# A change to a kernel

A Trainium2 kernel in raw Bass. Each change is traced through the code before it is run; then its result is given, and at the end why.

## The inputs

From the reference program:

~~~python
D_MODEL = 1024
BATCH = 1
SEQ = 256
DEPTH = 2
DEC_BATCH = 8
DEC_SEQ = 1
PAST_LEN = 256
PAGE_SIZE = 128
N_HEADS = 16
HEAD_DIM = D_MODEL // N_HEADS
MOBA_BLOCK = 256
MOBA_TOPK = 3
QUERY_CHUNK = 64
CONV_WIDTH = 31
D_FF = 2816
N_EXPERTS = 8
MOE_TOPK = 2
D_FF_EXPERT = 3584
EXPERT_GROUP = 128
N_ATTN_LAYERS = (DEPTH + 1) // 2
N_CONV_LAYERS = DEPTH // 2
LN_EPS = 1e-5
DEEPNORM_ALPHA = (2 * DEPTH) ** 0.25
DEEPNORM_BETA = (8 * DEPTH) ** -0.25
kernel_name = 'moba_conformer_moe_decoder_step'
~~~

The reference program's inputs, by name, type and shape:

~~~text
x_prompt: float32 [1, 256, 1024]
x_sample: float32 [8, 1, 1024]
cache_k: float32 [1, 20, 128, 16, 64]
cache_v: float32 [1, 20, 128, 16, 64]
state_conv: float32 [1, 8, 30, 1024]
page_table: int32 [8, 2]
c_prompt: float32 [1, 1024]
c_sample: float32 [8, 1024]
ada_w: float32 [2, 1024, 6144]
ada_b: float32 [2, 6144]
ln_g: float32 [2, 2, 1024]
ln_b: float32 [2, 2, 1024]
attn_w_qkv: float32 [1, 1024, 3072]
attn_w_o: float32 [1, 1024, 1024]
conv_w_pw1: float32 [1, 1024, 2048]
conv_b_pw1: float32 [1, 2048]
conv_w_dw: float32 [1, 31, 1024]
conv_b_dw: float32 [1, 1024]
conv_ln_g: float32 [1, 1024]
conv_ln_b: float32 [1, 1024]
conv_w_pw2: float32 [1, 1024, 1024]
conv_b_pw2: float32 [1, 1024]
ffn_w1: float32 [1, 1024, 2816]
ffn_w3: float32 [1, 1024, 2816]
ffn_w2: float32 [1, 2816, 1024]
moe_w_router: float32 [1, 1024, 8]
moe_b_router: float32 [1, 8]
moe_w1: float32 [1, 8, 1024, 3584]
moe_w3: float32 [1, 8, 1024, 3584]
moe_w2: float32 [1, 8, 3584, 1024]
~~~

## The kernel

This version passes the check below. Parts that the changes do not touch are left out, as marked.

~~~python
from contextlib import ExitStack
import concourse.bass as bass
from concourse import mybir
F32 = mybir.dt.float32
F32R = mybir.dt.float32r
I32 = mybir.dt.int32
U32 = mybir.dt.uint32
ALU = mybir.AluOpType
ACT = mybir.ActivationFunctionType
AX = mybir.AxisListType
P = 128
D = 1024
KC = D // P
TP = 256
NS = 8
T = TP + NS
TILES = ((0, 128), (128, 128), (256, NS))
H, HD = 16, 64
PAST = 256
PAGES = PAST // P
CW = 31
FF = 2816
FM = FF // P
NE = 8
FE = 3584
EJ = FE // 512
# ... lines 27 to 32 stand in the diff
RING = 7
SLOTW = 2048
UNITS = 2
UW = SLOTW // UNITS
SPLITS = 4
# ... lines 38 to 40 left out
PRM_LNG, PRM_LNB, PRM_PW1, PRM_BDW, PRM_CLG, PRM_CLB, PRM_PW2, PRM_DW = 96, 128, 160, 176, 184, 192, 200, 256
# ... lines 42 to 45 left out
ES = len(EXPERT_SLOTS)
EU = ES * UNITS
def last_unit(kind, j):
    return UNITS * (EXPERT_SLOTS.index((kind, j, 1)) + 1) - 1
def build(nc, x_prompt, x_sample, cache_k, cache_v, state_conv, page_table, c_prompt, c_sample,
# ... lines 51 to 55 left out
    with ctx:
        def sb(name, shape, dt=F32, at=ctx):
            return at.enter_context(nc.sbuf_tensor(name, shape, dt))
        sems = {}
        def ev(name):
            if name not in sems:
                sems[name] = ctx.enter_context(nc.semaphore(name))
            return sems[name]
# ... lines 64 to 70 left out
        zT = sb("zT", [P, KC, T])
        prm = sb("prm", [P, 512])
        adaT = sb("adaT", [P, 2, 48, 9])
        ident = sb("ident", [P, P])
        ones = sb("ones", [P, P])
        mean_w = sb("mean_w", [P, P])
        before = sb("before", [P, P])
        iota_slot = sb("iota_slot", [P, P])
# ... lines 79 to 81 left out
        expert_v = sb("expert_v", [P, MORE])
        eps_t = sb("eps_t", [P, 1])
        std = sb("std", [P, T])
        rstd = sb("rstd", [P, T])
# ... lines 86 to 91 stand in the diff
        arena = sb("arena", [P, arena_w], at=pre)
        def carve(start):
            at = [start]
            def take(n, parts=P):
                a = at[0]
                at[0] += n
                assert at[0] <= arena_w, at[0]
                return arena[0:parts, a:a + n]
            return take
        A = carve(0)
# ... lines 102 to 106 left out
        kx_s = A(D)
        scT = A(2 * P).rearrange("p (g r) -> p g r", g=2)
        S_p = A(2 * 384).rearrange("p (i n) -> p i n", i=2)
        P_p = A(2 * 384).rearrange("p (i n) -> p i n", i=2)
        PT_p = A(2 * 384).rearrange("p (i n) -> p i n", i=2)
        dist_p = A(384)
        dist_s = A(PAST)
        arow = A(2 * 512).rearrange("p (i n) -> p i n", i=2)
        e16 = A(16)
        e8 = A(NS)
        e8T = rstd[0:NS, 0:P]
        slope8 = A(H)
        slope8_c = A(1)
        st_p = A(16)
        ss = A(H, NS)
        t16 = A(H)
        s_self = A(8)
        S_s = S_p[:, 0, 0:PAST]
        diag = S_p[:, 1, 0:P]
        P_s = P_p[:, 0, 0:PAST]
        PT_s = PT_p[:, 0, 0:PAST].rearrange("p (g r) -> p g r", g=2)
        PD = std[0:NS, 0:P]
        pv_s = std[:, P:2 * P]
        cT = A(KC * 32).rearrange("p (c n) -> p c n", n=32)
        fold = A(9)
        r_off = 2 * KC * T + 2 * D + D + 2 * D + D + 2 * P + 4 * 384
        rows = arena[:, r_off:r_off + 512].rearrange("p (i n) -> p i n", i=4)
        c_off = 2 * KC * T + 2 * D + D + 2 * D + D + 2 * P
        c_rows = arena[0:9, c_off:c_off + D]
        zflat = zT[:, :, :].rearrange("p c t -> p (c t)")
        q_s = zflat[0:NS, 0:D]
# ... lines 138 to 142 left out
        C = carve(0)
        st_rows = C(2 * D).rearrange("p (i n) -> p i n", i=2)
        _ = C(KC * T - 2 * D)
        up = C(KC * (CW - 1 + TP)).rearrange("p (c t) -> p c t", c=KC)
        us = C(KC * NS * CW).rearrange("p (c n j) -> p c n j", c=KC, n=NS)
        ydw = C(KC * T).rearrange("p (c t) -> p c t", t=T)
# ... lines 149 to 154 stand in the diff
        ffn = ExitStack()
        _below = sb("_below_g", [P, KC * T], at=ffn)
        g_hi_f = sb("g_hi_f", [P, FM, T], F32R, at=ffn)
        g_lo_f = sb("g_lo_f", [P, FM, T], F32R, at=ffn)
        ffn.close()
        moe = ExitStack()
# ... lines 161 to 175 left out
        rank_w = sb("rank_w", [P, 3, ITEMS + 1], at=moe)
        gate_w = sb("gate_w", [P, 3, ITEMS + 1], at=moe)
        rank_c = sb("rank_c", [P, 3], at=moe)
        rank_n = sb("rank_n", [P, 3], at=moe)
        gate_c = sb("gate_c", [P, 3], at=moe)
        more_f = sb("more_f", [P, MORE], at=moe)
        scan = sb("scan", [P, 2, 2 * MORE], at=moe)
        place = sb("place", [P, MORE], at=moe)
        at_place = sb("at_place", [P, MORE + 1, MORE], at=moe)
        at_value = sb("at_value", [P, MORE + 1, MORE], at=moe)
        n_items = sb("n_items", [P, 1], I32, at=moe)
        column_of = sb("column_of", [P, ITEMS + 1], I32, at=moe)
        expert_of = sb("expert_of", [P, ITEMS + 1], I32, at=moe)
        list_f = sb("list_f", [P, 2, ITEMS + 1], at=moe)
        hflat = hT[:, :, :].rearrange("p c t -> p (c t)")
        out_sb = hflat[:, 0:D]
        sel_t = hflat[:, D:D + 384].rearrange("p (i n) -> p i n", i=3)
# ... lines 193 to 197 left out
        def block(name, w, c0, k0=0, kn=KC, split=True):
            src = w[k0 * P:(k0 + kn) * P, c0:c0 + 256].rearrange("(k p) n -> p k n", p=P)
            stream.append((name, [(0, kn * 256, kn, src, None)], "split" if split else "pe"))
        def ada(layer, j):
            for half in range(2):
                block(("ada", layer, j, half), ada_w[layer], j * 512 + half * 256, split=False)
        def pages(name, cache, n, consumer):
            stream.append((name, [(g * D, D, 1, cache, (n, g)) for g in range(PAGES)], consumer))
# ... lines 206 to 213 stand in the diff
            block(("qkv", j), w_qkv, j * 256)
        for (c, k), (layer, j) in zip(filler_at, fillers):
# ... lines 216 to 218 left out
        for n in range(NS):
            pages(("V", n), cache_v[0], n, "pe")
        for j in range(4):
            block(("wo", j), w_o, j * 256)
# ... lines 223 to 228 stand in the diff
        for j in range(4):
            block(("p1", j), conv_w_pw1[0], j * 256)
# ... lines 231 to 251 left out
        def wait_slot(eng, name):
            n = index[name]
            eng.wait_ge(slot_sem[n % RING], loaded[n])
        psum_filled, psum_drained = ev("psum_filled"), ev("psum_drained")
        order = []
# ... lines 257 to 263 stand in the diff
            with eng.Fori(NE, ITEMS) as w:
# ... lines 265 to 270 stand in the diff
            def __call__(self, ins, sem=None, by=1):
# ... lines 272 to 276 left out
            def add(self, sem, by):
                self.settle()
                self.eng.sem_inc(sem, by)
                self.n[id(sem)] = self.n.get(id(sem), 0) + by
            def reach(self, behind):
                self.eng.wait_ge(self.sem, self.n[id(self.sem)] - behind)
            def settle(self):
                for key, sem in self.open.items():
                    self.eng.wait_ge(sem, self.n[key])
                self.open = {}
            def announce(self, name):
                self.settle()
                self.eng.sem_inc(ev(name), 1)
        @block_.tensor
        def _(pe):
            def group(name):
                n = len(order)
                if n >= NBANK:
                    pe.wait_ge(psum_drained, n - NBANK + 1)
                order.append(name)
                where[name] = n
                return banks[:, n % NBANK, :]
            def filled(ins):
                ins.then_inc(psum_filled, 1)
# ... lines 301 to 335 left out
            def ada_turn():
                layer, j = pending.pop(0)
                i = layer * 12 + j
                pe.wait_ge(ev("ada_row_kept"), i + 1)
                bk = group(("adaT", layer, j))
                for m in range(4):
                    mm = pe.matmul(bk[:, 9 * m:9 * m + 9], arow[:, i % 2, m * P:(m + 1) * P], fold, start=True, stop=True)
                filled(mm)
            def filler():
                layer, j = todo.pop(0)
                ada_rows(layer, j)
                if len(pending) > 1:
                    ada_turn()
# ... lines 349 to 354 left out
            def mean_chunk(i, z, c):
                pe.wait_ge(ev("ln_chunk_ready"), KC * i + c + 1)
                mm = pe.matmul(stat[:, 0:T], mean_w[:, :], z[:, c, :], start=(c == 0), stop=(c == KC - 1))
                if c == KC - 1:
                    mm.then_inc(ev("stats_filled"), 1)
# ... lines 360 to 388 left out
            for k in range(KC):
                bk = group(("xT", k))
                for i, (t0, tn) in enumerate(TILES):
                    src = kx_tok[:, i, k * P:(k + 1) * P] if i < 2 else kx_s[0:NS, k * P:(k + 1) * P]
# ... lines 393 to 409 left out
            for c in range(KC):
# ... lines 411 to 420 left out
                filler()
                for hh in range(2):
                    pe.wait_ge(ev("probs_ready"), 2 * c + hh + 1)
                    bk = group(("probsT", c, hh))
# ... lines 425 to 431 stand in the diff
                    r, cols = slice(hh * HD, (hh + 1) * HD), slice((2 * c + hh) * HD, (2 * c + hh + 1) * HD)
# ... lines 433 to 440 stand in the diff
            for g in range(PAGES):
                mm = pe.transpose(bk[:, g * P:(g + 1) * P], scT[:, g, :], ident[:, :])
            filled(mm)
# ... lines 444 to 470 left out
            filled(mm)
            pe.wait_ge(ev("attn_ready"), 1)
            dense([("wo", j) for j in range(4)], h_hi, h_lo, mean_behind(0, zT))
            norm(0, zT, sq)
# ... lines 475 to 480 stand in the diff
                two = [group(("f2", cb, m)) for m in range(2)]
# ... lines 482 to 502 left out
            for k in range(KC):
                bk = group(("stT", k))
                for i in range(2):
# ... lines 506 to 516 stand in the diff
            norm(2, ydw, sq)
            pe.wait_ge(ev("conv_ready"), 2)
            dense([("p2", j) for j in range(4)], h_hi, h_lo, mean_behind(3, zT))
            norm(3, zT, sq)
# ... lines 521 to 541 left out
            out_b = banks[:, 4:6, :].rearrange("p b n -> p (b n)")
# ... lines 543 to 545 left out
            def gather():
                for k in range(KC):
                    for i, (t0, tn) in enumerate(TILES):
                        mm = pe.matmul(xT_b[:, k * P:(k + 1) * P], h_tok[0:tn, i, k * P:(k + 1) * P], sel_t[0:tn, i, :],
                                       start=(i == 0), stop=(i == 2))
                mm.then_inc(ev("moe_x_filled"), 1)
            pe.wait_ge(psum_drained, len(order))
# ... lines 553 to 559 stand in the diff
                        n = s * UNITS + u % UNITS
                        pe.wait_ge(ev("moe_lo_ready"), EU * w + n + 1)
                        hi, lo = w_hi[:, n % SPLITS, :], w_lo[:, n % SPLITS, :]
                        if kind == "w2":
                            if u == 0:
                                pe.wait_ge(ev("moe_g_lo_ready"), EJ * w + j + 1)
                            if u == 0 and j == 0:
                                pe.wait_ge(ev("moe_out_kept"), w + 1)
# ... lines 568 to 583 left out
                        mm.then_inc(ev("moe_units_used"), 1)
# ... lines 585 to 589 left out
                        for jj in range(EJ):
                            if n == last_unit("w3", jj) + TURN:
                                pe.wait_ge(ev("moe_g_ready"), EJ * w + jj + 1)
                                if jj == 0:
                                    pe.wait_ge(ev("moe_y_added"), KC * w + 1)
# ... lines 595 to 597 left out
                pe.wait_ge(ev("moe_sel_ready"), w + 2)
                gather()
                pe.wait_ge(ev("moe_out_kept"), w + 2)
                pe.wait_ge(ev("moe_gs_kept"), w + 1)
                for k in range(KC):
                    if k >= 2:
                        pe.wait_ge(ev("moe_y_added"), KC * w + k)
                    bk = (gT_b, gs_b)[k % 2]
                    pe.matmul(bk[:, 0:T], out_sb[:, k * P:(k + 1) * P], gs[:, :], start=True, stop=True)\
                      .then_inc(ev("moe_y_filled"), 1)
# ... lines 608 to 613 left out
        def _(act):
            def see(name):
                n = where[name]
                act.wait_ge(psum_filled, n + 1)
                return banks[:, n % NBANK, :]
            def free(name):
                act.wait_ge(psum_drained, where[name] + 1)
            def norm(i, z, s):
# ... lines 622 to 626 left out
                act.activation(std[:, :], banks[:, 7, 0:T], ACT.Sqrt, bias=eps_t[:, 0:1]).then_inc(ev("ln_std_ready"), 1)
            def split(name):
# ... lines 629 to 633 left out
                for u in range(UNITS):
                    o, e = u * UW, min((u + 1) * UW, size)
                    act.copy(w_hi[:, (q * UNITS + u) % SPLITS, 0:e - o], ring[:, n % RING, o:e]).then_inc(ev("w_hi_ready"), 1)
# ... lines 637 to 640 left out
            def operand(i):
                for half in range(2):
                    c = slice(4 * half, 4 * half + 4)
                    act.wait_ge(ev("h_part_ready"), 2 * i + half + 1)
                    act.copy(h_hi[:, c, :], hT[:, c, :]).then_inc(ev("h_hi_ready"), 1)
# ... lines 646 to 652 left out
            for c in range(KC):
                for hh in range(2):
                    act.wait_ge(ev("scores_ready"), 2 * c + hh + 1)
                    for i, cols in enumerate((slice(0, P), slice(P, 384))):
                        k = 2 * hh + i
                        last = act.activation(P_p[:, hh, cols], S_p[:, hh, cols], ACT.Exp, bias=st_p[:, 4 + k:5 + k],
                                              scale=0.125, accum_out=st_p[:, 8 + k:9 + k])
                        last.then_inc(ev("exps_ready"), 1)
# ... lines 661 to 663 left out
            act.activation(s_self[:, 5:6], s_self[:, 0:1], ACT.Exp, bias=s_self[:, 3:4],
                           scale=0.125).then_inc(ev("sample_exps_ready"), 1)
# ... lines 666 to 672 left out
            for j in range(FF // 256):
# ... lines 674 to 679 left out
                for m in range(2):
                    act.wait_ge(ev("gm_ready"), 2 * j + m + 1)
                    act.copy(g_hi_f[:, 2 * j + m, :], gm[:, m, :]).then_inc(ev("gm_hi_ready"), 1)
# ... lines 683 to 688 left out
            for m in range(KC):
# ... lines 690 to 693 left out
                act.activation(sgc[:, m % 2, :], bk[:, 0:T], ACT.Sigmoid,
                               bias=prm[:, PRM_PW1 + KC + m:PRM_PW1 + KC + m + 1]).then_inc(ev("sigmoid_ready"), 1)
# ... lines 696 to 701 stand in the diff
                for c in range(4 * half, 4 * half + 4):
                    last = act.activation(hT[:, c, :], ydw[:, c, :], ACT.Silu, scale=prm[:, PRM_CLG + c:PRM_CLG + c + 1],
                                          bias=prm[:, PRM_CLB + c:PRM_CLB + c + 1])
                    last.then_inc(ev("conv_silu_ready"), 1)
                act.wait_ge(ev("conv_silu_ready"), 4 * half + 4)
                act.copy(h_hi[:, 4 * half:4 * half + 4, :], hT[:, 4 * half:4 * half + 4, :]).then_inc(ev("h_hi_ready"), 1)
# ... lines 708 to 712 left out
            out_b = banks[:, 4:6, :].rearrange("p b n -> p (b n)")
            xT_b = banks[:, 2:4, :].rearrange("p b n -> p (b n)")
            def gathered(n):
                act.wait_ge(ev("moe_x_filled"), n)
                act.copy(x_hi[:, :], xT_b).then_inc(ev("moe_x_hi_ready"), 1)
# ... lines 718 to 724 stand in the diff
                    s = n // UNITS
                    if n % UNITS == 0:
                        act.wait_ge(slot_sem[pos_of(s)], w * (16 * ES // RING) + moe_loaded(s))
# ... lines 728 to 733 stand in the diff
                            act.activation(g_tok[:, :], banks[:, 2 * (j % 2), :], ACT.Silu)\
                               .then_inc(ev("moe_silu_ready"), 1)
# ... lines 736 to 745 stand in the diff
            step = Steps(dve, ev("vector_step"))
            settle, announce = step.settle, step.announce
            taken = [0]
            def take(name):
                n = taken[0]
                assert order[n] == name, (order[n], name)
                taken[0] += 1
                dve.wait_ge(psum_filled, n + 1)
                return banks[:, n % NBANK, :]
            def drained(ins, by=1):
                step(ins, psum_drained, by)
            def ada_row(layer, j):
                bk = take(("ada", layer, j))
                drained(dve.tensor_copy(arow[:, (layer * 12 + j) % 2, :], bk[:, :]))
                announce("ada_row_kept")
                pending.append((layer, j))
            def ada_turn():
                layer, j = pending.pop(0)
                bk = take(("adaT", layer, j))
                plus = 1.0 if (4 * j // KC) % 3 else 0.0
                bias = prm[:, layer * 48 + 4 * j:layer * 48 + 4 * j + 4].unsqueeze(2).to_broadcast([P, 4, 9])
                drained(dve.scalar_tensor_tensor(adaT[:, layer, 4 * j:4 * j + 4, :], bk[:, 0:36].rearrange("p (m n) -> p m n", n=9),
                                                 plus, bias, ALU.add, ALU.add))
            def filler():
                layer, j = todo.pop(0)
                ada_row(layer, j)
                if len(pending) > 1:
                    ada_turn()
# ... lines 774 to 849 left out
            drained(dve.tensor_copy(cT[:, :, 0:9], bk[:, 0:72].rearrange("p (c n) -> p c n", n=9)))
            announce("cT_ready")
            for k in range(KC):
                bk = take(("xT", k))
                drained(dve.tensor_copy(xT[:, k, :], bk[:, 0:T]))
# ... lines 855 to 863 left out
            for j in range(12):
                for m in range(2):
                    bk = take((("qkv", j), m))
                    c = 2 * j + m
                    drained(dve.tensor_copy(qkT[:, c, :] if c < 2 * KC else zT[:, c - 2 * KC, :], bk[:, 0:T]))
                split_behind(("qkv", j))
            announce("qkv_ready")
            for i, (t0, tn) in enumerate(TILES):
                for half in range(2):
                    bk = take((("v_tok", i), half))
                    cols = slice(half * 512, (half + 1) * 512)
                    drained(dve.tensor_copy(v_tok[:, i, cols] if i < 2 else v_s[:, cols], bk[0:tn, :]))
            announce("v_ready")
            for i, (t0, tn) in enumerate(TILES):
                for half in range(2):
                    bk = take((("k_tok", i), half))
                    cols = slice(half * 512, (half + 1) * 512)
                    drained(dve.tensor_copy(kx_tok[:, i, cols] if i < 2 else kx_s[0:NS, cols], bk[0:tn, :]))
            announce("k_ready")
            for half in range(2):
                bk = take(("q_s", half))
                drained(dve.tensor_copy(q_s[:, half * 512:(half + 1) * 512], bk[0:NS, :]))
            announce("q_s_ready")
            todo = list(fillers)
            for c in range(KC):
                for hh in range(2):
                    bk = take(("qk_scores", c, hh))
                    slope = 2.0 ** (-8.0 * (2 * c + hh + 1) / H)
                    drained(dve.scalar_tensor_tensor(S_p[:, hh, :], dist_p, 8.0 * slope, bk[:, 0:384], ALU.mult, ALU.add))
# ... lines 893 to 902 left out
                for half in range(2):
                    bk = take(("q_all", c, half))
                    drained(dve.tensor_tensor(prod, K[:, :, half * 512:(half + 1) * 512],
# ... lines 906 to 919 left out
                filler()
                for hh in range(2):
# ... lines 922 to 934 stand in the diff
            dve.sem_inc(ev("sample_scores_ready"), 1)
            step(dve.tensor_tensor(prod8, q_s, kx_s[0:NS, :], ALU.mult))
# ... lines 937 to 940 left out
            drained(dve.scalar_tensor_tensor(S_s, dist_s, slope8_c, bk[:, 0:PAST], ALU.mult, ALU.add))
            bk = take("self_s")
            drained(dve.tensor_tensor(t16, bk[:, 0:H], e16, ALU.mult))
# ... lines 944 to 962 left out
            drained(dve.tensor_copy(PT_s, bk[:, 0:PAST].rearrange("p (g r) -> p g r", g=2)))
            bk = take("PD")
            drained(dve.tensor_copy(PD, bk[0:NS, 0:P]))
            announce("sample_probsT_ready")
            pv = pv_s.rearrange("p (c n r) -> p c n r", c=KC, n=NS)
            for n in range(NS):
                bk = take(("pv_s", n))
                drained(dve.tensor_copy(pv[:, :, n, :], bk[:, 0:2 * KC].rearrange("p (c r) -> p c r", c=KC)))
            bk = take("self_pv")
            settle()
            drained(dve.tensor_tensor(pv_s, pv_s, bk[:, 0:P], ALU.add))
# ... lines 974 to 986 left out
            for c in range(KC):
                residual_chunk(0, 2, c, take((("wo", c // 2), c % 2)), drained)
# ... lines 989 to 993 left out
            for m in range(FM):
# ... lines 995 to 1004 left out
                if m % 2:
                    step.add(psum_drained, 4)
                    split_behind(f3)
                    for mm in (m - 1, m):
# ... lines 1009 to 1014 stand in the diff
                for kb in range(2):
                    split_behind(("f2", cb, kb))
                for m in range(2):
                    residual_chunk(0, 5, 2 * cb + m, take(("f2", cb, m)), drained)
# ... lines 1019 to 1021 left out
            for k in range(KC):
                bk = take(("stT", k))
                drained(dve.tensor_copy(us[:, k, :, 0:CW - 1], bk[:, 0:240].rearrange("p (n j) -> p n j", n=NS)))
# ... lines 1025 to 1027 left out
            def tap(j, c):
                ins = dve.scalar_tensor_tensor(ydw[:, c, 0:TP], up[:, c, j:j + TP], w_dw(j, c), ydw[:, c, 0:TP], ALU.mult, ALU.add)
                step(ins)
            for j in range(4):
                pair = (2 * j, 2 * j + 1)
                ba = [take((("p1", j), m)) for m in range(2)]
                for m in range(2):
                    take((("p1g", j), m))
                    c = 2 * j + m
                    dve.wait_ge(ev("sigmoid_ready"), c + 1)
                    bias = prm[:, PRM_PW1 + c:PRM_PW1 + c + 1]
# ... lines 1039 to 1044 stand in the diff
                    b_dw = prm[:, PRM_BDW + c:PRM_BDW + c + 1]
                    taps = prm[:, PRM_DW + c:PRM_DW + c + (CW - 1) * KC + 1:KC].unsqueeze(1).to_broadcast([P, NS, CW])
                    step(dve.tensor_tensor(us_prod, us[:, c, :, :], taps, ALU.mult))
                    step(dve.tensor_scalar(ydw[:, c, 0:TP], up[:, c, 0:TP], w_dw(0, c), b_dw, ALU.mult, ALU.add))
# ... lines 1049 to 1058 stand in the diff
                         ev("ln_chunk_ready"))
            announce("u_ready")
            for half in range(2):
                bk = take(("u_p", half))
                drained(dve.tensor_copy(u_p[:, half * 512:(half + 1) * 512], bk[0:CW - 1, :]))
            for half in range(2):
                bk = take(("u_s", half))
                drained(dve.tensor_copy(u_s[:, half * 512:(half + 1) * 512], bk[0:NS, :]))
# ... lines 1067 to 1072 left out
            for c in range(KC):
                bk = take((("p2", c // 2), c % 2))
                drained(dve.tensor_scalar(tmp_c, bk[:, 0:T], prm[:, PRM_PW2 + c:PRM_PW2 + c + 1], None, ALU.add))
                settle()
                residual_chunk(1, 2, c, tmp_c, step)
                if c % 2:
# ... lines 1079 to 1084 stand in the diff
            step(dve.memset(logit[:, :, :], 0.0))
            step(dve.memset(rank_w[:, :, :], -1.0))
# ... lines 1087 to 1089 left out
            for i, (t0, tn) in enumerate(TILES):
                (drained if i == 2 else step)(dve.tensor_copy(logit[0:tn, i, :], bk[0:tn, 8 * i:8 * i + 8]))
# ... lines 1092 to 1123 left out
            for i, (t0, tn) in enumerate(TILES):
                for half in range(2):
                    bk = take((("h_tok", i), half))
                    drained(dve.tensor_copy(h_tok[0:tn, i, half * 512:(half + 1) * 512], bk[0:tn, :]))
# ... lines 1128 to 1131 left out
            step(dve.memset(scan[:, :, :], 0.0))
            settle()
            for g in range(1, GROUPS):
# ... lines 1135 to 1143 stand in the diff
                step(dve.tensor_tensor(scan[:, 1 - a % 2, MORE:], scan[:, a % 2, MORE:],
                                       scan[:, a % 2, MORE - (1 << a):2 * MORE - (1 << a)], ALU.add))
                settle()
                a += 1
            total = scan[:, a % 2, MORE:]
            step(dve.tensor_scalar(n_items[:, :], total[:, MORE - 1:MORE], float(NE), None, ALU.add))
            step(dve.scalar_tensor_tensor(place[:, :], total, float(NE), more_f[:, :], ALU.add, ALU.mult))
            settle()
            step(dve.tensor_scalar(place[:, :], place[:, :], -1.0, None, ALU.add))
            step(dve.memset(list_f[:, :, :], 0.0))
            settle()
            step(dve.tensor_tensor(at_place[:, :, :], iota_place[:, :].unsqueeze(2).to_broadcast([P, MORE + 1, MORE]),
# ... lines 1156 to 1167 left out
            step(dve.tensor_copy(expert_of[:, :], list_f[:, 1, :]))
            for g in range(1, GROUPS):
# ... lines 1170 to 1197 stand in the diff
                        c = dve.value_load(column_of[0:1, bass.ds(w, 1)], min_val=0, max_val=ITEMS)
                        dve.tensor_copy(gate_c[:, :], gate_w[:, :, bass.ds(c, 1)].rearrange("p i o -> p (i o)")).then_inc(moe_step, 1)
                        dve.wait_ge(moe_step, 2 * w + 2)
                        for i in range(3):
                            last = dve.tensor_scalar(gsel_t[:, i, :], iota_slot[:, :], rank_c[:, i:i + 1], gate_c[:, i:i + 1],
                                                     ALU.is_equal, ALU.mult)
                            last.then_inc(ev("moe_gsel_ready" if i == 2 else "moe_gsel_parts"), 1)
                    if n == 12 + SPLITS - 1:
                        dve.wait_ge(ev("moe_gs_filled"), w + 1)
                        dve.tensor_copy(gs, banks[:, 7, 0:T]).then_inc(ev("moe_gs_kept"), 1)
                    if n == 30:
                        dve.wait_ge(ev("moe_gsel_ready"), w + 2)
                        dve.wait_ge(ev("moe_gsel_parts"), 2 * w + 4)
                        dve.wait_ge(ev("moe_sel_parts"), 2 * w + 2)
                        c = dve.value_load(column_of[0:1, bass.ds(w + 1, 1)], min_val=0, max_val=ITEMS)
                        dve.tensor_copy(rank_c[:, :], rank_w[:, :, bass.ds(c, 1)].rearrange("p i o -> p (i o)")).then_inc(moe_step, 1)
                        select(2 * w + 3, w + 1)
                    for j in range(EJ):
                        if n == last_unit("w3", j) + SPLITS - 1:
                            dve.wait_ge(ev("moe_units_used"), EU * w + SPLITS + last_unit("w3", j) + 1)
                            dve.wait_ge(ev("moe_silu_ready"), EJ * w + j + 1)
                            dve.tensor_tensor(g_tok[:, :], g_tok[:, :], banks[:, 2 * (j % 2) + 1, :], ALU.mult)\
                               .then_inc(ev("moe_g_ready"), 1)
                        if n == last_unit("w3", j) + TURN + SPLITS - 1:
# ... lines 1222 to 1236 stand in the diff
                step(dve.scalar_tensor_tensor(zT[:, c, 0:TP], zT[:, c, 0:TP], col(1, 5, c), xT[:, c, 0:TP], ALU.mult, ALU.add))
            settle()
            step(dve.tensor_tensor(zT[:, :, TP:T], xT[:, :, TP:T], t8[:, :, :], ALU.add))
            settle()
            dve.sem_inc(ev("ln_chunk_ready"), KC)
            norm(4, zT[:, :, :], PRM_LNG + 3 * KC, PRM_LNB + 3 * KC, xT)
            dve.sem_inc(ev("y_ready"), 1)
            for i, (t0, tn) in enumerate(TILES):
                for half in range(2):
                    bk = take((("y", i), half))
                    drained(dve.tensor_copy(h_tok[0:tn, i, half * 512:(half + 1) * 512], bk[0:tn, :]))
                announce("y_tok_ready")
        @block_.sync
# ... lines 1250 to 1255 stand in the diff
                    (rows[0:32, 1, :], ln_b.rearrange("l s (c p) -> (l s c) p", p=P)),
                    (rows[32:48, 1, :], conv_b_pw1.rearrange("l (c p) -> (l c) p", p=P)),
# ... lines 1258 to 1263 left out
                sp.dma_start(dst, src).then_inc(ev("params_loaded"), 16)
            sp.dma_start(kx_tok, x_prompt[0].rearrange("(i p) d -> p i d", p=P)).then_inc(ev("x_loaded"), 16)
            sp.dma_start(kx_s[0:NS, :], x_sample[:, 0, :]).then_inc(ev("x_loaded"), 16)
            sp.dma_start(wr[:, :, :], moe_w_router[0].rearrange("(k p) e -> p k e", p=P)).then_inc(ev("router_loaded"), 16)
            sp.dma_start(br[:, :], moe_b_router).then_inc(ev("router_loaded"), 16)
            def ring_free(n):
                if n >= RING:
                    name, _loads, who = stream[n - RING]
                    if who == "dve":
                        sp.wait_ge(ev("key_slots_used"), name[1] + 1)
                    elif who == "split":
# ... lines 1275 to 1280 stand in the diff
                    if page is None:
# ... lines 1282 to 1288 stand in the diff
            def expert_load(e, s):
                kind, j, part = EXPERT_SLOTS[s]
                if kind == "w2":
                    src = moe_w2[0][bass.ds(e, 1), j * 512 + part * 256:j * 512 + (part + 1) * 256, :].rearrange("o (k p) n -> p (o k) n", p=P)
                else:
                    w = moe_w1 if kind == "w1" else moe_w3
                    src = w[0][bass.ds(e, 1), part * 512:(part + 1) * 512, j * 512:(j + 1) * 512].rearrange("o (k p) n -> p (o k) n", p=P)
                dst = ring[:, pos_of(s), :].rearrange("p (k n) -> p k n", n=src.shape[-1])
                sp.dma_start(dst, src).then_inc(slot_sem[pos_of(s)], 16)
            def expert(e, w, s):
                sp.wait_ge(ev("moe_lo_ready"), EU * w + UNITS * (s - RING + 1))
                expert_load(e, s)
# ... lines 1301 to 1309 left out
            sp.wait_ge(ev("moe_list_ready"), 1)
            items = sp.value_load(n_items[0:1, 0:1], min_val=NE, max_val=ITEMS)
# ... lines 1312 to 1317 left out
            for i, (t0, tn) in enumerate(TILES):
                sp.wait_ge(ev("y_tok_ready"), i + 1)
                dst = y_prompt[0, t0:t0 + tn, :] if i < 2 else y_sample[:, 0, :]
                sp.dma_start(dst, h_tok[0:tn, i, :]).then_inc(ev("y_stored"), 16)
            sp.wait_ge(ev("y_stored"), 16 * 3)
        @block_.gpsimd
        def _(pool):
# ... lines 1325 to 1364 left out
            for _i in range(1):
                pool.sem_inc(ev("constants_ready"), 1)
# ... lines 1367 to 1393 left out
def kernel(**inputs):
# ... lines 1395 to 1400 left out
    for name in _INS:
        a = _np.ascontiguousarray(inputs[name])
        arrays[f"in_{name}_dram"] = a
        args.append(nc.dram_tensor(f"in_{name}_dram", a.shape, _mybir.dt.from_np(a.dtype), kind="ExternalInput").ap())
    for i, (shape, dtype) in enumerate(_OUTS):
        dt = _mybir.dt.from_np(_np.dtype(dtype))
        args.append(nc.dram_tensor(f"out_{i}_dram", shape, dt, kind="ExternalOutput").ap())
# ... lines 1408 to 1410 left out
~~~

## The check

Each version is built for the chip and then run in the instruction-level simulator with its race detector on. The run must end, and the outputs must be finite and agree with the reference within bounds. A version can fail by a data race, a semaphore race, a deadlock, NaN or inf, wrong values, a read of memory that it has not written, or a refusal by the build. The simulator fills memory that was never written with NaN and refuses most reads of bytes that still belong to an earlier tile.

## Change 1, to the kernel above

~~~diff
--- before.py
+++ after.py
@@ -27,6 +27,7 @@
 GROUPS = 3
 ITEMS = GROUPS * NE
 MORE = ITEMS - NE
+PE_TAPS = 12
 ALPHA = float(4.0 ** 0.25)
 EPS = 1e-5
 MASKED = -1e30
@@ -86,6 +87,7 @@
         t8 = sb("t8", [P, KC, NS])
         wr = sb("wr", [P, KC, NE])
         br = sb("br", [1, NE])
+        pages_sb = sb("pages_sb", [1, NS * PAGES], I32)
         banks = ctx.enter_context(nc.psum_tensor("banks", [P, 8, 512], F32))
         pre = ExitStack()
         arena_w = 16000
@@ -149,6 +151,7 @@
         sgc = C(2 * T).rearrange("p (i t) -> p i t", i=2)
         us_prod = C(NS * CW).rearrange("p (n j) -> p n j", n=NS)
         tmp_c = C(T)
+        dw_diag = C(4 * P).rearrange("p (i n) -> p i n", i=4)
         u_p = C(D, CW - 1)
         u_s = C(D, NS)
         pre.close()
@@ -206,8 +209,8 @@
         fillers = [(0, j) for j in range(4, 12)] + [(1, j) for j in range(12)]
         filler_at = []
         for c in range(KC):
-            filler_at += [(c, 0), (c, 1)] + ([(c, 2)] if c < 4 else [])
-        assert len(filler_at) == len(fillers)
+            filler_at.append((c, 0))
+        late = fillers[KC:]
         for j in range(4):
             ada(0, j)
         for j in range(12):
@@ -223,6 +226,8 @@
         for j in range(FF // 256):
             block(("f1", j), ffn_w1[0], j * 256)
             block(("f3", j), ffn_w3[0], j * 256)
+            ada(*late[j])
+        ada(*late[-1])
         for cb in range(4):
             for kb in range(3):
                 block(("f2", cb, kb), ffn_w2[0], cb * 256, kb * KC, min(KC, FM - kb * KC))
@@ -257,7 +262,8 @@
         where = {}
         block_ = ctx.enter_context(nc.Block())
         def passes(eng, item):
-            with eng.Fori(0, NE) as w:
+            item(0, first=True)
+            with eng.Fori(1, NE) as w:
                 item(w)
             eng.wait_ge(ev("moe_list_ready"), 1)
             items = eng.value_load(n_items[0:1, 0:1], min_val=NE, max_val=ITEMS)
@@ -265,6 +271,7 @@
                 with eng.If(items > w):
                     item(w)
                 eng.nop()
+            return items
         class Steps:
             def __init__(self, eng, sem):
                 self.eng, self.sem, self.n, self.open = eng, sem, {}, {}
@@ -425,7 +432,6 @@
                     pe.transpose(bk[:, 0:P], P_p[:, hh, 0:P], ident[:, :])
                     pe.transpose(bk[:, P:TP], P_p[:, hh, P:TP], ident[:, :])
                     filled(pe.transpose(bk[:, TP:384], P_p[:, hh, TP:384], ident[:, :]))
-                filler()
                 pe.wait_ge(ev("probsT_ready"), c + 1)
                 bk = group(("attn", c))
                 for hh in range(2):
@@ -433,8 +439,6 @@
                     pe.matmul(bk[r, 0:TP], v_tok[:, 0, cols], PT_p[:, hh, 0:TP], start=True, stop=False)
                     mm = pe.matmul(bk[r, P:TP], v_tok[:, 1, cols], PT_p[:, hh, TP:384], start=False, stop=True)
                 filled(mm)
-                if c < 4:
-                    filler()
             ada_turn()
             pe.wait_ge(ev("sample_scores_ready"), 1)
             bk = group("scores_s")
@@ -475,6 +479,9 @@
             pe.wait_ge(ev("h_ready"), 2)
             for j in range(FF // 256):
                 dense([("f1", j), ("f3", j)], h_hi, h_lo)
+                filler()
+            filler()
+            ada_turn()
             pe.wait_ge(ev("g_ready"), 1)
             behind = mean_behind(1, zT)
             for cb in range(4):
@@ -506,11 +513,23 @@
                     mm = pe.transpose(bk[:, i * 120:(i + 1) * 120], st_rows[0:120, i, k * P:(k + 1) * P], ident[0:120, 0:120])
                 filled(mm)
             pe.wait_ge(ev("h_ready"), 3)
+            def taps(c):
+                pe.wait_ge(ev("u_chunk_ready"), c // 2 + 1)
+                bk = group(("taps", c))
+                for i in range(PE_TAPS):
+                    pe.wait_ge(ev("diag_ready"), c * PE_TAPS + i + 1)
+                    j = CW - PE_TAPS + i
+                    mm = pe.matmul(bk[:, 0:TP], dw_diag[:, (c * PE_TAPS + i) % 4, :], up[:, c, j:j + TP],
+                                   start=(i == 0), stop=(i == PE_TAPS - 1))
+                    if i < PE_TAPS - 1:
+                        mm.then_inc(ev("diag_used"), 1)
+                filled(mm)
             for j in range(4):
                 dense([("p1", j), ("p1g", j)], h_hi, h_lo)
-                if j:
-                    mean_chunk(2, ydw, 2 * j - 2)
-                    mean_chunk(2, ydw, 2 * j - 1)
+                taps(2 * j)
+                taps(2 * j + 1)
+            for c in range(KC - 2):
+                mean_chunk(2, ydw, c)
             pe.wait_ge(ev("u_ready"), 1)
             turn("u_p", lambda c: up[:, c, TP:TP + CW - 1], CW - 1, 2)
             turn("u_s", lambda c: us[:, c, :, CW - 1], NS, 2)
@@ -553,7 +572,7 @@
             pe.sem_inc(ev("moe_units_used"), SPLITS)
             pe.wait_ge(ev("moe_sel_ready"), 1)
             gather()
-            def expert(w):
+            def expert(w, first=False):
                 pe.wait_ge(ev("moe_x_lo_ready"), w + 1)
                 for s, (kind, j, part) in enumerate(EXPERT_SLOTS):
                     for u in range(2 * part, 2 * part + UNITS):
@@ -696,6 +715,18 @@
                 if m % 2:
                     split_behind(a)
                     split_behind(g)
+                    for c in (m - 1, m):
+                        for i in range(PE_TAPS):
+                            n = c * PE_TAPS + i
+                            if n >= 4:
+                                cc, ii = divmod(n - 4, PE_TAPS)
+                                if ii == PE_TAPS - 1:
+                                    act.wait_ge(psum_filled, where[("taps", cc)] + 1)
+                                else:
+                                    act.wait_ge(ev("diag_used"), cc * (PE_TAPS - 1) + ii + 1)
+                            j = CW - PE_TAPS + i
+                            act.activation(dw_diag[:, n % 4, :], ident[:, :], ACT.Copy,
+                                           scale=prm[:, PRM_DW + j * KC + c:PRM_DW + j * KC + c + 1]).then_inc(ev("diag_ready"), 1)
             norm(2, ydw, sq)
             for half in range(2):
                 act.wait_ge(ev("conv_normed"), half + 1)
@@ -718,7 +749,11 @@
             act.wait_ge(ev("u_stored"), 32)
             act.sem_inc(ev("moe_out_kept"), 1)
             gathered(1)
-            def expert(w):
+            def tail(w):
+                act.wait_ge(ev("moe_units_used"), EU * w + SPLITS + EU)
+                act.copy(out_sb, out_b).then_inc(ev("moe_out_kept"), 1)
+                gathered(w + 2)
+            def expert(w, first=False):
                 def unit_used(n):
                     act.wait_ge(ev("moe_units_used"), EU * w + SPLITS + n + 1)
                 for n in range(EU):
@@ -728,6 +763,8 @@
                     act.wait_ge(ev("moe_units_used"), EU * w + n + 1)
                     o = (n % UNITS) * UW
                     act.copy(w_hi[:, n % SPLITS, :], ring[:, pos_of(s), o:o + UW]).then_inc(ev("moe_hi_ready"), 1)
+                    if n == SPLITS - 1 and not first:
+                        tail(w - 1)
                     for j in range(EJ):
                         if n == last_unit("w1", j) + SPLITS - 1:
                             unit_used(last_unit("w1", j))
@@ -736,10 +773,8 @@
                         if n == last_unit("w3", j) + TURN + SPLITS - 1:
                             act.wait_ge(ev("moe_gT_filled"), EJ * w + j + 1)
                             act.copy(g_hi[:, j % 2, :], banks[:, 6, :]).then_inc(ev("moe_g_hi_ready"), 1)
-                unit_used(EU - 1)
-                act.copy(out_sb, out_b).then_inc(ev("moe_out_kept"), 1)
-                gathered(w + 2)
-            passes(act, expert)
+            items = passes(act, expert)
+            tail(items - 1)
             norm(4, zT[:, :, :], hT[:, :, :])
         @block_.vector
         def _(dve):
@@ -922,13 +957,10 @@
                     bk = take(("probsT", c, hh))
                     drained(dve.tensor_copy(PT_p[:, hh, :], bk[:, 0:384]))
                 announce("probsT_ready")
-                filler()
                 bk = take(("attn", c))
                 step(dve.tensor_copy(h_hi[:, c, 0:TP], bk[:, 0:TP]))
                 settle()
                 drained(dve.tensor_tensor(h_lo[:, c, 0:TP], bk[:, 0:TP], h_hi[:, c, 0:TP].bitcast(F32), ALU.subtract))
-                if c < 4:
-                    filler()
             ada_turn()
             settle()
             prod8 = zflat[0:NS, D:2 * D]
@@ -1009,6 +1041,9 @@
                         dve.wait_ge(ev("gm_hi_ready"), mm + 1)
                         step(dve.tensor_tensor(g_lo_f[:, mm, :], gm[:, mm % 2, :], g_hi_f[:, mm, :].bitcast(F32), ALU.subtract))
                     settle()
+                    filler()
+            filler()
+            ada_turn()
             announce("g_ready")
             residual_start()
             for cb in range(4):
@@ -1039,6 +1074,7 @@
                     step(dve.scalar_tensor_tensor(up[:, c, CW - 1:CW - 1 + TP], ba[m][:, 0:TP], bias, sgc[:, m, 0:TP], ALU.add, ALU.mult))
                     step(dve.scalar_tensor_tensor(us[:, c, :, CW - 1], ba[m][:, TP:T], bias, sgc[:, m, TP:T], ALU.add, ALU.mult))
                 step.add(psum_drained, 4)
+                dve.sem_inc(ev("u_chunk_ready"), 1)
                 split_behind(("p1", j))
                 split_behind(("p1g", j))
                 for c in pair:
@@ -1049,10 +1085,14 @@
                     settle()
                     step(dve.tensor_reduce(t8[:, c, :], us_prod, AX.X, ALU.add))
                     settle()
-                for i in range(1, CW):
+                for i in range(1, CW - PE_TAPS):
                     for c in pair:
                         step.reach(1)
                         tap(i, c)
+                settle()
+                for c in pair:
+                    bk = take(("taps", c))
+                    drained(dve.tensor_tensor(ydw[:, c, 0:TP], ydw[:, c, 0:TP], bk[:, 0:TP], ALU.add))
                 settle()
                 for c in pair:
                     step(dve.tensor_scalar(ydw[:, c, TP:T], t8[:, c, :], prm[:, PRM_BDW + c:PRM_BDW + c + 1], None, ALU.add),
@@ -1079,6 +1119,15 @@
                     split_behind(("p2", c // 2))
             norm(3, zT[:, :, :], PRM_LNG + 2 * KC, PRM_LNB + 2 * KC, xT)
             modulate(None, 1, 3, part=False)
+            moe_step = ev("moe_vector_step")
+            def select(n, w):
+                dve.wait_ge(moe_step, n)
+                for i in range(3):
+                    last = dve.tensor_scalar(sel_t[:, i, :], iota_slot[:, :], rank_c[:, i:i + 1], None, ALU.is_equal)
+                    if i == 2:
+                        last.then_inc(ev("moe_sel_ready"), 1)
+                    else:
+                        last.then_inc(ev("moe_sel_parts"), 1)
             dve.wait_ge(ev("u_stored"), 32)
             step(dve.tensor_scalar(xT[:, :, :], xT[:, :, :], ALPHA, None, ALU.mult))
             step(dve.memset(zT[:, :, :], 0.0), ev("moe_y_added"))
@@ -1135,9 +1184,12 @@
                 (drained if g == GROUPS - 1 else step)(
                     dve.tensor_scalar(more_f[:, (g - 1) * NE:g * NE], bk[:, 24:32], float(P * g), None, ALU.is_gt))
             settle()
-            step(dve.tensor_copy(scan[:, 0, MORE:], more_f[:, :]))
             for i, (t0, tn) in enumerate(TILES):
                 step(dve.tensor_scalar(rank_w[0:tn, i, 0:NE], rank_w[0:tn, i, 0:NE], -1.0, None, ALU.add))
+            settle()
+            dve.tensor_copy(rank_c[:, :], rank_w[:, :, 0]).then_inc(moe_step, 1)
+            select(1, 0)
+            step(dve.tensor_copy(scan[:, 0, MORE:], more_f[:, :]))
             settle()
             a = 0
             while 1 << a < MORE:
@@ -1170,28 +1222,27 @@
                 step(dve.tensor_scalar(rank_w[:, :, g * NE:(g + 1) * NE], rank_w[:, :, 0:NE], float(-P * g), None, ALU.add))
             announce("moe_list_ready")
             xT_b = banks[:, 2:4, :].rearrange("p b n -> p (b n)")
-            moe_step = ev("moe_vector_step")
-            def select(n, w):
-                dve.wait_ge(moe_step, n)
-                for i in range(3):
-                    last = dve.tensor_scalar(sel_t[:, i, :], iota_slot[:, :], rank_c[:, i:i + 1], None, ALU.is_equal)
-                    if i == 2:
-                        last.then_inc(ev("moe_sel_ready"), 1)
-                    else:
-                        last.then_inc(ev("moe_sel_parts"), 1)
             def gathered(n):
                 dve.wait_ge(ev("moe_x_hi_ready"), n)
                 dve.tensor_tensor(x_lo[:, :], xT_b, x_hi[:, :].bitcast(F32), ALU.subtract).then_inc(ev("moe_x_lo_ready"), 1)
-            dve.tensor_copy(rank_c[:, :], rank_w[:, :, 0]).then_inc(moe_step, 1)
-            select(1, 0)
             dve.sem_inc(ev("moe_gsel_ready"), 1)
             gathered(1)
-            def expert(w):
+            def tail(w):
+                gathered(w + 2)
+                for k in range(KC):
+                    dve.wait_ge(ev("moe_y_filled"), KC * w + k + 1)
+                    if k == 0:
+                        dve.wait_ge(ev("moe_y_added"), KC * w + 1)
+                    dve.tensor_tensor(zT[:, k, :], zT[:, k, :], banks[:, 6 + k % 2, 0:T], ALU.add)\
+                       .then_inc(ev("moe_y_added"), 1)
+            def expert(w, first=False):
                 for n in range(EU):
                     s, o = n // UNITS, (n % UNITS) * UW
                     dve.wait_ge(ev("moe_hi_ready"), EU * w + n + 1)
                     dve.tensor_tensor(w_lo[:, n % SPLITS, :], ring[:, pos_of(s), o:o + UW],
                                       w_hi[:, n % SPLITS, :].bitcast(F32), ALU.subtract).then_inc(ev("moe_lo_ready"), 1)
+                    if n == SPLITS - 1 and not first:
+                        tail(w - 1)
                     if n == 4:
                         dve.wait_ge(ev("moe_gsel_ready"), w + 1)
                         dve.wait_ge(ev("moe_gsel_parts"), 2 * w + 2)
@@ -1222,15 +1273,9 @@
                             dve.wait_ge(ev("moe_g_hi_ready"), EJ * w + j + 1)
                             dve.tensor_tensor(g_lo[:, j % 2, :], banks[:, 6, :], g_hi[:, j % 2, :].bitcast(F32), ALU.subtract)\
                                .then_inc(ev("moe_g_lo_ready"), 1)
-                gathered(w + 2)
-                for k in range(KC):
-                    dve.wait_ge(ev("moe_y_filled"), KC * w + k + 1)
-                    if k == 0:
-                        dve.wait_ge(ev("moe_y_added"), KC * w + 1)
-                    dve.tensor_tensor(zT[:, k, :], zT[:, k, :], banks[:, 6 + k % 2, 0:T], ALU.add)\
-                       .then_inc(ev("moe_y_added"), 1)
             dve.sem_inc(ev("moe_gsel_parts"), 2)
-            passes(dve, expert)
+            items = passes(dve, expert)
+            tail(items - 1)
             dve.drain()
             for c in range(KC):
                 step(dve.tensor_tensor(t8[:, c, :], zT[:, c, TP:T], adaT[:, 1, 5 * KC + c, 1:9], ALU.mult))
@@ -1250,6 +1295,7 @@
         def _(sp):
             sp.dma_start(c_rows[0:1, :], c_prompt).then_inc(ev("c_loaded"), 16)
             sp.dma_start(c_rows[1:9, :], c_sample).then_inc(ev("c_loaded"), 16)
+            sp.dma_start(pages_sb[:, :], page_table.rearrange("(o n) g -> o (n g)", o=1)).then_inc(ev("pages_loaded"), 16)
             for dst, src in (
                     (rows[0:96, 0, :], ada_b.rearrange("l (r p) -> (l r) p", p=P)),
                     (rows[96:128, 0, :], ln_g.rearrange("l s (c p) -> (l s c) p", p=P)),
@@ -1275,6 +1321,7 @@
                         sp.wait_ge(ev("w_lo_ready"), UNITS * (split_no[name] + 1))
                     else:
                         sp.wait_ge(psum_filled, used[n - RING])
+            phys_of = {}
             for n, (_name, loads, _who) in enumerate(stream):
                 ring_free(n)
                 for at, width, kn, src, page in loads:
@@ -1282,7 +1329,11 @@
                         dst = ring[:, n % RING, at:at + width].rearrange("p (k n) -> p k n", k=kn)
                     else:
                         seq, g = page
-                        phys = sp.value_load(page_table[seq:seq + 1, g:g + 1], min_val=0, max_val=src.shape[0] - 1)
+                        if (seq, g) not in phys_of:
+                            sp.wait_ge(ev("pages_loaded"), 16)
+                            i = seq * PAGES + g
+                            phys_of[seq, g] = sp.value_load(pages_sb[0:1, i:i + 1], min_val=0, max_val=src.shape[0] - 1)
+                        phys = phys_of[seq, g]
                         dst = ring[:, n % RING, at:at + width]
                         src = src[bass.ds(phys, 1)].rearrange("o s h d -> (o s) (h d)")
                     sp.dma_start(dst, src).then_inc(slot_sem[n % RING], 16)
~~~

### Trace

1. Hunks in order.
- `PE_TAPS = 12`: constant.
- `pages_sb`: [1,16] I32 in SBUF.
- `dw_diag`: 512 words in region C, so `u_p` and `u_s` move up.
- `filler_at`: 8 entries; `late = fillers[KC:]`.
- Stream: one `ada` call after each f1/f3 pair, plus one more.
- `passes`: item 0 peeled, `items` returned.
- PE: two filler sites leave attention; 12 enter the FFN; `taps(c)` groups; `mean_chunk` calls moved; `expert` signature.
- ACT: diagonals into `dw_diag` with `diag_ready`; `tail` moved into the next pass at n=3.
- DVE: the same filler moves; `u_chunk_ready`; 18 remaining taps plus a `taps` drain; `select` moved earlier; `tail` moved.
- SP: `pages_sb` load, `phys_of` cache.

2. Filler counts. `fillers` has 8 + 12 = 20 entries. Attention keeps one `filler()` per c, consuming (0,4)..(0,11). `late` has 12 entries, (1,0)..(1,11). FF//256 = 11, so the stream carries `late[0..10]` and then `late[-1]` = (1,11). PE calls `filler()` 11 times plus one, then `ada_turn()`; DVE does likewise (m odd, 11 times, plus one). Layer 0 is complete before its gates are used, and layer 1 before `announce("g_ready")`. The placement at lines 216 to 218 is not printed. The counts agree.

3. Which memory do the moved fillers use? `ada_row` writes `arow[:, (layer*12+j) % 2, :]`, and `ada_turn` reads it with `fold`. Both are carved from `arena`, which was opened on `pre`. `pre.close()` comes before `ffn`, so `_below_g`, `g_hi_f` and `g_lo_f` take the same addresses. Before the change every filler ended in attention, before any FFN write. Now fillers run while `g_hi_f` and `g_lo_f` are being filled. Do the words overlap?

4. Words per partition for region A. `c_off` = 2·8·264 + 2·1024 + 1024 + 2·1024 + 1024 + 256 = 10624, which is exactly the sum of takes through `scT`, so `S_p` starts there. Lines 102 to 106 are unprinted, but `r_off` = 10624 + 1536 = 12160 fits the same reading as the start of `PT_p`. Continuing:
- `PT_p` 768: 12160 to 12928.
- `dist_p` 384: to 13312.
- `dist_s` 256: to 13568.
- `arow` 1024: 13568 to 14592, with row 0 at 13568..14080 and row 1 at 14080..14592.
- The later small takes bring `cT` to 14689..14945 and `fold` to 14954.

FFN tensors: `_below_g` 8·264 = 2112; `g_hi_f` 22·264 = 5808, so 2112..7920; `g_lo_f` 7920..13728.
So 13568..13728 belongs to both: `arow` row 0, columns 0..159, and `g_lo_f` chunk m=21 (13464..13728), columns 104..263. `cT` and `fold` lie above 13728 and are safe.

5. Order of those writes. At m=21 the DVE runs `step(dve.tensor_tensor(g_lo_f[:, mm, :], ...))` for mm = 20 and 21, then `settle()`, then `filler()`. This is the eleventh FFN filler, (1,10): i = 22, i % 2 = 0, so `tensor_copy(arow[:, 0, :], bk[:, :])` writes 512 words on all 128 partitions. Words 13568..13728 now hold conditioning rows rather than the low part of g. The next filler, (1,11), has i = 23 and uses row 1, above the overlap. Nothing rewrites `g_lo_f` before `announce("g_ready")`. PE then waits on `g_ready` and runs the f2 groups, whose operands include this tensor.

6. Is it a race instead? Both writes are on the DVE with a `settle()` between. PE reads of row 0 for (1,8) come in the j=9 turn, and the DVE takes that bank before j=10, so the m=21 write follows it. PE reads `arow` for (1,10) after `ada_row_kept`, and nothing writes row 0 afterwards. Everything is ordered, all bytes have been written, and values are finite. adaT stays right; `g_lo_f` chunk 21 is wrong for tokens 104..263.

7. Size of the error. A true low part is about 2^-12 or less of g. The replacement is a partial product of the condition with `ada_w`, of ordinary size on 36 of the 128 partitions and zero on the others, multiplied by rows of `ffn_w2`. It reaches zT for 160 of 264 tokens, then the norms and the top-2 routing. A kernel built on hi/lo splits is checked closely, so this should exceed the bounds.

8. Conv taps. `n = c*12 + i`, slots n % 4. At n=4, ACT waits `diag_used` ≥ 1. At n=15 it needs n-4 = 11, that is ii = 11, and takes the `psum_filled` branch of `("taps", 0)`. At n=16, cc=1, ii=0 gives 12, which is 11 increments from chunk 0 plus one. PE waits `diag_ready` n+1. Taps j = 19..30 go to PE and 0..18 stay on DVE. Each `u_chunk_ready` follows `step.add`, which settles the `up` writes. `take` order p1, p1g, taps matches PE's group order, and the last chunk is ordered the same way. No cycle.

9. `dw_diag` spans 9536..10048 of region C. `u_s` ends at 12096, within 16000. ACT writes it only after p1 results, so after PE's f2 reads. Closed by PE's in-order matmuls.

10. Tail move. ACT at pass w, n=3 waits `EU*w + 4`; `tail(w-1)` waits `EU*(w-1) + SPLITS + EU`, the same number, with EU = 84. Then `moe_out_kept` becomes w+1, which PE needs for the y matmuls of w-1 and for w2 of w. `gathered(w+1)` satisfies PE's `moe_x_lo_ready` ≥ w+1 before unit 0, and ACT needs unit 0 only at n=4. DVE adds reach KC·w+1. After the loops, `tail(items - 1)` closes the last pass, with items ≥ NE. No deadlock.

11. `select` early: `sel_t` lies in `hT`, and the h_tok groups have already been taken, so PE's reads of `hT` for them are over. `rank_w` is settled. `pages_sb` is waited through `pages_loaded`. Sixteen live SP registers are plausible; the Trainium skill does not say the limit. An ACTIVATE with a [128,1] scale operand is a documented form.

12. Weighing. The overlap of `arow` row 0 with `g_lo_f` is met on every schedule and is fully ordered, so no race report should precede it. The remaining risks (register count, Copy with a pointer scale) are weak. The forecast is finite outputs that disagree with the reference.

Verdict before the run: it gives wrong values (chance of passing: 10 in 100).

### Result

The version read memory that it had not written, or went out of bounds.

~~~text
RuntimeError: Attempt to read data for sbuf tensor g_lo_f (id: 35) accessed memory that's potentially conflicting with
  - arena (line 59, 
~~~

## Why change 1 failed

Another version passed the same check. Against the failing version (the hunks that bear on the fault; 5 others are left out):

~~~diff
--- before.py
+++ after.py
@@ -88,9 +88,13 @@
         wr = sb("wr", [P, KC, NE])
         br = sb("br", [1, NE])
         pages_sb = sb("pages_sb", [1, NS * PAGES], I32)
+        arow = sb("arow", [P, 2, 512])
+        cT_sb = sb("cT_sb", [P, KC * 32])
+        cT = cT_sb[:, :].rearrange("p (c n) -> p c n", n=32)
+        fold = sb("fold", [P, 9])[:, :]
         banks = ctx.enter_context(nc.psum_tensor("banks", [P, 8, 512], F32))
         pre = ExitStack()
-        arena_w = 16000
+        arena_w = 14900
         arena = sb("arena", [P, arena_w], at=pre)
         def carve(start):
             at = [start]
@@ -113,7 +117,6 @@
         PT_p = A(2 * 384).rearrange("p (i n) -> p i n", i=2)
         dist_p = A(384)
         dist_s = A(PAST)
-        arow = A(2 * 512).rearrange("p (i n) -> p i n", i=2)
         e16 = A(16)
         e8 = A(NS)
         e8T = rstd[0:NS, 0:P]
@@ -129,8 +132,6 @@
         PT_s = PT_p[:, 0, 0:PAST].rearrange("p (g r) -> p g r", g=2)
         PD = std[0:NS, 0:P]
         pv_s = std[:, P:2 * P]
-        cT = A(KC * 32).rearrange("p (c n) -> p c n", n=32)
-        fold = A(9)
         r_off = 2 * KC * T + 2 * D + D + 2 * D + D + 2 * P + 4 * 384
         rows = arena[:, r_off:r_off + 512].rearrange("p (i n) -> p i n", i=4)
         c_off = 2 * KC * T + 2 * D + D + 2 * D + D + 2 * P
~~~

`arow` is carved from `arena`. Lines 102 to 106 are not printed, but counting from the printed `c_off` (10624, where `S_p` starts) through the takes that follow, its row 0 lies at words 13568 to 14080. After `pre.close()` the FFN tensors reuse the space: 2112 + 5808 + 5808 puts `g_lo_f` at 7920 to 13728, so 160 words are shared, all in chunk m=21 (columns 104 to 263).

Before the change no filler ran in the FFN; now 12 do. At m=21 the DVE writes `g_lo_f`, settles, then `filler()` copies (1,10) into `arow[:, 0, :]` (i = 22). The shared bytes become `arena` data. PE's f2 read of that chunk after `g_ready` is very likely the refused read: the message names `g_lo_f` and `arena`.

The deciding rule is the check's own: most reads of bytes that still belong to an earlier tile are refused, and this read is among them.

Moving `arow` to its own tensor cures it. `cT` must move too: with `arow` gone it would fall to 13665 to 13921, its first 63 words inside `g_lo_f`. The five hunks left out of the diff are not printed and are not judged here.

By the code, a chip would be harmed: the later, ordered copy really overwrites operand bytes.

The trace in hindsight. Steps 3 to 5 found the cause, and their numbers recount correctly. Step 6 chose the wrong outcome: "Everything is ordered, all bytes have been written, and values are finite." It assumed that only never-written bytes trip the memory check. The printed check also "refuses most reads of bytes that still belong to an earlier tile". Here the last writer went through `arena` and the reader through `g_lo_f`, so the run stops at the read, before any output is compared. Step 12 repeated the error, and the size argument in step 7 was never reached (not run).

Step 4's remark that `cT` and `fold` "are safe" holds for `cT` only while `arow` sits below it.

The kernel before the change, which passes, has the same overlap. There all 20 fillers end in attention, so `g_lo_f` is written after the last use of `arow`.

To carry over. When work moves past the point where a scratch region is closed and reused, sum the word offsets of every buffer it still writes against the tensors placed there. If the bytes are later read, in order, under the other tensor's name, first forecast the simulator's refusal of the read (it refuses most such reads), not wrong values.
